# Order of the per-head HGRN2 recurrence work on the tensor engine: score matmuls, value transposes and initial-state products

A Trainium2 kernel in raw Bass, reviewed for correctness before it was run.

## The reference

~~~python
import jax, jax.numpy as jnp
from jax import lax
import numpy as np
D_MODEL = 2048
BATCH = 1
SEQ = 256
DEPTH = 1
DEC_BATCH = 8
DEC_SEQ = 8
PAST_LEN = 2048
PAGE_SIZE = 128
MIX_WIDTH = D_MODEL
POOL_WIDTH = MIX_WIDTH // 2
POOL_WINDOWS = (2, 4, 8, 16)
POOL_GROUPS = len(POOL_WINDOWS)
POOL_GROUP_DIM = POOL_WIDTH // POOL_GROUPS
POOL_CACHE = max(POOL_WINDOWS) - 1
HG_WIDTH = MIX_WIDTH - POOL_WIDTH
HG_HEAD_DIM = 128
HG_HEADS = HG_WIDTH // HG_HEAD_DIM
CHUNK = 16
D_FF = ((8 * D_MODEL // 3 + 255) // 256) * 256
IN_COLS = POOL_WIDTH + 4 * HG_WIDTH
EPS = 1e-6
kernel_name = "hybrid_pool_hgrn2_decode_step"
def rms_norm(x, g):
    x32 = x.astype(jnp.float32)
    y = x32 * lax.rsqrt(jnp.mean(x32 * x32, axis=-1, keepdims=True) + EPS)
    return (y * g.astype(jnp.float32)).astype(x.dtype)
def pool_mix(u, prev, pos0, w_pool, pool_scale):
    B, T, _ = u.shape
    full = jnp.concatenate([prev.astype(u.dtype), u], axis=1)
    cs = jnp.cumsum(full.astype(jnp.float32), axis=1)
    cs = jnp.concatenate([jnp.zeros((B, 1, POOL_WIDTH), jnp.float32), cs], axis=1)
    end = cs[:, POOL_CACHE + 1:]
    pos = pos0 + jnp.arange(T)
    means = []
    for gi, w in enumerate(POOL_WINDOWS):
        sl = slice(gi * POOL_GROUP_DIM, (gi + 1) * POOL_GROUP_DIM)
        start = cs[:, POOL_CACHE + 1 - w:POOL_CACHE + 1 - w + T, sl]
        cnt = jnp.minimum(pos + 1, w).astype(jnp.float32)[None, :, None]
        means.append((end[..., sl] - start) / cnt)
    pooled = jnp.concatenate(means, axis=-1) - u.astype(jnp.float32)
    pooled = pooled.reshape(B, T, POOL_GROUPS, POOL_GROUP_DIM)
    out = jnp.einsum('btgc,gcd->btgd', pooled, w_pool.astype(jnp.float32))
    out = out.reshape(B, T, POOL_WIDTH) * pool_scale.astype(jnp.float32)
    return out.astype(u.dtype), full[:, -POOL_CACHE:]
def hgrn2_recurrence(q, k, v, logf, S0):
    B, T, H, K = q.shape
    V = v.shape[-1]
    pad = (-T) % CHUNK
    n = (T + pad) // CHUNK
    def prep(a):
        a = jnp.pad(a.astype(jnp.float32), ((0, 0), (0, pad), (0, 0), (0, 0)))
        return a.reshape(B, n, CHUNK, H, a.shape[-1]).transpose(1, 0, 3, 2, 4)
    qs, ks, vs, gs = prep(q), prep(k), prep(v), prep(logf)
    causal = jnp.tril(jnp.ones((CHUNK, CHUNK), bool))[:, :, None]
    def step(S, inp):
        qc, kc, vc, gc = inp
        b = jnp.cumsum(gc, axis=2)
        diff = b[:, :, :, None, :] - b[:, :, None, :, :]
        decay = jnp.exp(jnp.where(causal, diff, -jnp.inf))
        scores = jnp.einsum('bhtk,bhsk,bhtsk->bhts', qc, kc, decay)
        o = (jnp.einsum('bhts,bhsv->bhtv', scores, vc)
             + jnp.einsum('bhtk,bhkv->bhtv', qc * jnp.exp(b), S))
        b_last = b[:, :, -1:, :]
        S = (jnp.exp(b_last[:, :, 0, :])[..., None] * S
             + jnp.einsum('bhsk,bhsv->bhkv', kc * jnp.exp(b_last - b), vc))
        return S, o
    S, o = lax.scan(step, S0.astype(jnp.float32), (qs, ks, vs, gs))
    o = o.transpose(1, 0, 3, 2, 4).reshape(B, n * CHUNK, H, V)[:, :T]
    return o, S
def run_group(x, pool_prev, S_prev, pos0, lbs, norm1, w_in, w_pool, pool_scale,
              hg_norm, w_o, norm2, w_gate, w_up, w_down, norm_f):
    B, T, _ = x.shape
    pools, states = [], []
    for l in range(DEPTH):
        h = rms_norm(x, norm1[l])
        z = h @ w_in[l]
        u, q, f, i, g = jnp.split(
            z, [POOL_WIDTH, POOL_WIDTH + HG_WIDTH, POOL_WIDTH + 2 * HG_WIDTH,
                POOL_WIDTH + 3 * HG_WIDTH], axis=-1)
        pool_out, pool_new = pool_mix(u, pool_prev[l], pos0, w_pool[l], pool_scale[l])
        lb = lbs[l]
        forget = lb + (1.0 - lb) * jax.nn.sigmoid(f.astype(jnp.float32))
        logf = jnp.log(forget)
        k_in = 1.0 - forget
        q_f = jax.nn.silu(q.astype(jnp.float32))
        heads = lambda a: a.reshape(B, T, HG_HEADS, HG_HEAD_DIM)
        o, S_new = hgrn2_recurrence(heads(q_f), heads(k_in), heads(i), heads(logf), S_prev[l])
        o = o * lax.rsqrt(jnp.mean(o * o, axis=-1, keepdims=True) + EPS)
        o = o * hg_norm[l].astype(jnp.float32).reshape(HG_HEADS, HG_HEAD_DIM)
        o = o.reshape(B, T, HG_WIDTH) * jax.nn.silu(g.astype(jnp.float32))
        mix = jnp.concatenate([pool_out, o.astype(x.dtype)], axis=-1) @ w_o[l]
        x = x + mix
        h2 = rms_norm(x, norm2[l])
        x = x + (jax.nn.silu(h2 @ w_gate[l]) * (h2 @ w_up[l])) @ w_down[l]
        pools.append(pool_new)
        states.append(S_new.astype(S_prev.dtype))
    return rms_norm(x, norm_f), jnp.stack(pools), jnp.stack(states)
def setup_inputs(seed: int = 0) -> dict:
    key = jax.random.key(seed)
    ks = jax.random.split(key, 20)
    nrm = lambda k, s, sc: jax.random.normal(k, s, jnp.float32) * sc
    return {
        "x_prompt": nrm(ks[0], (BATCH, SEQ, D_MODEL), 1.0),
        "x_sample": nrm(ks[1], (DEC_BATCH, DEC_SEQ, D_MODEL), 1.0),
        "cache_pool": nrm(ks[2], (DEPTH, DEC_BATCH, POOL_CACHE, POOL_WIDTH), 1.0),
        "state_hgrn": nrm(ks[3], (DEPTH, DEC_BATCH, HG_HEADS, HG_HEAD_DIM, HG_HEAD_DIM), 0.3),
        "lb_param": nrm(ks[4], (DEPTH + 1, HG_WIDTH), 0.1),
        "norm1": 1.0 + nrm(ks[5], (DEPTH, D_MODEL), 0.02),
        "w_in": nrm(ks[6], (DEPTH, D_MODEL, IN_COLS), D_MODEL ** -0.5),
        "w_pool": nrm(ks[7], (DEPTH, POOL_GROUPS, POOL_GROUP_DIM, POOL_GROUP_DIM), POOL_GROUP_DIM ** -0.5),
        "pool_scale": 1.0 + nrm(ks[8], (DEPTH, POOL_WIDTH), 0.02),
        "hg_norm": 1.0 + nrm(ks[9], (DEPTH, HG_WIDTH), 0.02),
        "w_o": nrm(ks[10], (DEPTH, MIX_WIDTH, D_MODEL), MIX_WIDTH ** -0.5),
        "norm2": 1.0 + nrm(ks[11], (DEPTH, D_MODEL), 0.02),
        "w_gate": nrm(ks[12], (DEPTH, D_MODEL, D_FF), D_MODEL ** -0.5),
        "w_up": nrm(ks[13], (DEPTH, D_MODEL, D_FF), D_MODEL ** -0.5),
        "w_down": nrm(ks[14], (DEPTH, D_FF, D_MODEL), D_FF ** -0.5),
        "norm_f": 1.0 + nrm(ks[15], (D_MODEL,), 0.02),
    }
def reference(x_prompt, x_sample, cache_pool, state_hgrn, lb_param, norm1, w_in, w_pool,
              pool_scale, hg_norm, w_o, norm2, w_gate, w_up, w_down, norm_f):
    lbs = jnp.cumsum(jax.nn.softmax(lb_param.astype(jnp.float32), axis=0), axis=0)
    weights = (norm1, w_in, w_pool, pool_scale, hg_norm, w_o, norm2, w_gate, w_up, w_down, norm_f)
    pool_zero = jnp.zeros((DEPTH, BATCH, POOL_CACHE, POOL_WIDTH), x_prompt.dtype)
    state_zero = jnp.zeros((DEPTH, BATCH, HG_HEADS, HG_HEAD_DIM, HG_HEAD_DIM), state_hgrn.dtype)
    y_prompt, pool_state_prompt, hgrn_state_prompt = run_group(
        x_prompt, pool_zero, state_zero, 0, lbs, *weights)
    y_sample, pool_state_sample, hgrn_state_sample = run_group(
        x_sample, cache_pool, state_hgrn, PAST_LEN, lbs, *weights)
    return (y_prompt, y_sample, pool_state_prompt, hgrn_state_prompt, pool_state_sample, hgrn_state_sample)
_drawn_inputs = setup_inputs
def setup_inputs(seed=0):
    import zlib
    import numpy as np
    out = dict(_drawn_inputs(seed))
    spreads = {}
    factors = {'pool_scale': 5.481, 'hg_norm': 7.692, 'norm2': 4.665, 'norm_f': 2.739}
    for name, (base, spread) in spreads.items():
        noise = np.random.default_rng([zlib.crc32(name.encode()), seed]).standard_normal(out[name].shape)
        drawn = base * np.exp(spread * noise) if base else spread * noise
        out[name] = __import__('jax').numpy.asarray(drawn.astype(out[name].dtype))
    for name, factor in factors.items():
        out[name] = (out[name] * factor).astype(out[name].dtype)
    return out
~~~

## The kernel before

This version passed the check below.

Parts that the change does not touch are left out, as marked.

~~~python
from contextlib import ExitStack
import concourse.bass as bass
from concourse import mybir
F32 = mybir.dt.float32
F32R = mybir.dt.float32r
BF16 = mybir.dt.bfloat16
U32 = mybir.dt.uint32
ALU = mybir.AluOpType
ACT = mybir.ActivationFunctionType
MUL, ADD, SUB = ALU.mult, ALU.add, ALU.subtract
P = 128
D = 2048
KD = D // P
HD = D // 2
TP, NB, TS = 256, 8, 8
NS = NB * TS
HB, HS = NB // 2, NS // 2
N = TP + NS
CH = 128
NC = TP // CH
PW = 1024
WINDOWS = (2, 4, 8, 16)
NG = len(WINDOWS)
GC = PW // NG
CACHE = max(WINDOWS) - 1
HEADS = 8
FF = 5632
KF = FF // P
BLOCKS = 4
KB = KF // BLOCKS
EPS = 1e-6
LP, LS = 7, 3
PARAMS = (("norm1", KD), ("norm2", KD), ("norm_f", KD), ("lb_param", 2 * HEADS),
          ("pool_scale", PW // P), ("hg_norm", HEADS))
C_ID = 0
C_MP = C_ID + P
C_MS = C_MP + LP * P
C_BM = C_MS + LS * (NS // 2)
C_IC = C_BM + NB // 2
C_END = C_IC + NG * 16
# ... lines 41 to 45 left out
PER_BLOCK = 2 * KB + KD
PUTS = LP + LS + 2
# ... lines 48 to 65 left out
def hybrid_kernel(nc, x_prompt, x_sample, cache_pool, state_hgrn, lb_param, norm1, w_in, w_pool, pool_scale,
# ... lines 67 to 75 left out
    with ctx:
        def keep(name, shape, dt=F32):
            return ctx.enter_context(nc.sbuf_tensor(name, shape, dt))
        def region(stack, tensors):
            return [stack.enter_context(nc.sbuf_tensor(n, s, d)) for n, s, d in tensors]
# ... lines 81 to 83 left out
        def sem(name):
            return ctx.enter_context(nc.semaphore(name))
# ... lines 86 to 125 left out
        UW = CACHE + TP + NB * (CACHE + TS)
# ... lines 127 to 142 left out
        bank = [ctx.enter_context(nc.psum_tensor(f"bank{i}", [P, 512], F32)) for i in range(8)]
# ... lines 144 to 169 left out
        zf_sig, f_ready, prod_ready, zq_sig, q_ready, qr_ready, kx_ready = (
            sem(n) for n in ("zf_sig", "f_ready", "prod_ready", "zq_sig", "q_ready",
                             "qr_ready", "kx_ready"))
        v_tr, k_tr, vt_ready, kt_ready, vm_ready, sc_mm, sc_put, put_go = (
            sem(n) for n in ("v_tr", "k_tr", "vt_ready", "kt_ready", "vm_ready", "sc_mm", "sc_put", "put_go"))
        v_thrice, k_thrice, v3_lo, k3_lo = (sem(n) for n in ("v_thrice", "k_thrice", "v3_lo", "k3_lo"))
        st_mm, s1_ready, s2_ready, s2_stored, sdec_ready, sn_mm, sn_ready, sn_stored = (
            sem(n) for n in ("st_mm", "s1_ready", "s2_ready", "s2_stored", "sdec_ready", "sn_mm", "sn_ready", "sn_stored"))
        o_mm, o_read, ostat_mm, ostd, orec, odiag, obc_mm, on_ready, mh_hi_s, mh_lo_s = (
            sem(n) for n in ("o_mm", "o_read", "ostat_mm", "ostd", "orec", "odiag", "obc_mm", "on_ready", "mh_hi_s",
                             "mh_lo_s"))
        g_sig, g_act, osum, gated, gm_hi, gm_lo = (
# ... lines 182 to 189 left out
        def after(eng, semaphore, value):
            if not isinstance(value, int) or value > 0:
                eng.wait_ge(semaphore, value)
        RMS_AT = 9
        AHEAD = 8
# ... lines 195 to 197 left out
        HALF = ((0, 8), (8, 16))
        HALF_D = ((0, 8), (8, KB))
        Y_DVE = ((0, slice(0, 512)), (0, slice(512, 1024)), (1, slice(0, 1024)), (1, slice(1024, D)), (2, slice(0, D)))
        Y_ACT = ((0, slice(1024, D)),)
# ... lines 202 to 206 left out
        def prod_in(level, which):
            m = (N if level < LS else TP) // 2 ** (level + 1)
            return tl[level][:, 0:m, which:which + 1].rearrange("p (m a) q -> p m (a q)", a=2)
        def right_half(ap, level):
            return ap.rearrange("p (m a j) -> p m a j", a=2, j=2 ** level)[:, :, 1, :]
        def load_params(eng, some, signal):
            at = 0
            for name, rows in PARAMS:
                if (name, rows) in some:
                    src = param_of[name]
                    src = src.rearrange("(r p) -> r p", p=P) if name == "norm_f" else src.rearrange("l (r p) -> (l r) p", p=P)
                    eng.dma_start(prow[at:at + rows, :], src).then_inc(signal, 16)
                at += rows
        def load_x(eng, half, i):
            cols = slice(half * HD, (half + 1) * HD)
            rows, src = (P, x_prompt[0, i * P:(i + 1) * P, cols]) if i < 2 else (NS, x_sample.rearrange("b t d -> (b t) d")[:, cols])
            eng.dma_start(xt[0:rows, i, cols], src).then_inc(x_loaded[half][i], 16)
        @block.sync
        def _(sp):
# ... lines 226 to 245 left out
            load(3, 1, win_v, (0, KD), 3 * P)
            with sp.Fori(2, (H0 // 2)) as i:
                for k in range(2):
                    load(2 * i + k, k, win_v, (0, KD), (2 * i + k) * P)
            with sp.Fori(0, HEADS // 2) as i:
                for k in range(2):
                    for j, part in enumerate((2, 1, 3)):
                        load(H0 + 6 * i + 3 * k + j, (3 * k + j) % 2, win_v, (0, KD),
                             part * PW + (2 * i + k) * P)
            with sp.Fori(0, HEADS // 2) as i:
# ... lines 256 to 275 left out
        def _(pe):
            def unit(n, par_, rhs, halves=HALF, between=(None, None), tile_wait=None,
                     after_tile=None):
                after(pe, unit_read, n - 1)
                last_k = halves[1][1] - 1
                for p, (k0, k1) in enumerate(halves):
                    pe.wait_ge(hi_ready, 2 * n + p + 1)
                    pe.wait_ge(lo_ready, 2 * n + p + 1)
                    for k in range(k0, k1):
                        if tile_wait is not None:
                            tile_wait(k)
                        r_hi, r_lo = rhs(k)
                        cols = slice(k * P, (k + 1) * P)
                        out = zb[par_][:, 0:N]
                        pe.matmul(out, whi[:, par_, cols], r_hi, start=(k == 0), stop=False)
                        pe.matmul(out, whi[:, par_, cols], r_lo, start=False, stop=False)
                        last = pe.matmul(out, wlo[:, par_, cols], r_hi, start=False, stop=(k == last_k))
                        if k == k1 - 1:
                            last.then_inc(piece_used, 1)
                        if after_tile is not None:
                            after_tile(k)
                    if between[p] is not None:
                        between[p]()
            def a_rhs(k):
                return a_hi[:, k, :], a_lo[:, k, :]
            def m_rhs(k):
# ... lines 302 to 306 left out
            def token_stats(out_bank, parts, which, signal):
                for i, (t0, t1) in enumerate(((0, P), (P, TP), (TP, N))):
                    for src in parts:
                        last = pe.matmul(out_bank[0:t1 - t0, i:i + 1], src[:, t0:t1], meanc[:, which:which + 1],
                                         start=src is parts[0], stop=src is parts[-1])
                last.then_inc(signal, 1)
            def to_all(out_bank, signal):
# ... lines 314 to 317 left out
            def x_transposes(k):
                if k % (KD // 2) == 0:
                    for i in range(3):
                        pe.wait_ge(x_loaded[k // (KD // 2)][i], 16)
                b4 = (SA, SB, SC, TV)[k % 4]
                if k >= 4:
                    pe.wait_ge((xres_act, alo_ready)[k % 2], (k // 2 - 1, k - 3)[k % 2])
                pe.transpose(b4[:, 0:P], xt[:, 0, k * P:(k + 1) * P], ident)
                pe.transpose(b4[:, P:TP], xt[:, 1, k * P:(k + 1) * P], ident)
                pe.transpose(b4[:, TP:N], xt[0:NS, 2, k * P:(k + 1) * P], ident[0:NS, 0:NS]).then_inc(xt_t, 1)
            pe.wait_ge(ident_loaded, 16)
            pe.wait_ge(norm1_loaded, 16)
            pe.transpose(TK[:, 0:KD], prow[0:KD, :], ident[0:KD, 0:KD]).then_inc(par_t, 1)
            for k in range(AHEAD):
                x_transposes(k)
            def x_tile(k):
                if k + AHEAD < KD:
                    x_transposes(k + AHEAD)
                if k == 2:
                    pe.wait_ge(par_loaded, 16 * (len(PARAMS) - 1))
                    pe.transpose(TK[:, P:P + n_par], prow, ident[0:n_par, 0:n_par]).then_inc(par_t, 1)
                pe.wait_ge(ahi_ready, k + 1)
                pe.wait_ge(alo_ready, k + 1)
# ... lines 341 to 344 left out
            def cache_tiles(g):
                pe.wait_ge(cache_loaded, 16)
                after(pe, cache_in, g)
                for c in range(2):
                    cols = slice((2 * g + c) * P, (2 * g + c + 1) * P)
                    last = pe.transpose(OT[:, c * P:c * P + NB * CACHE], cache_t[:, cols],
                                        ident[0:NB * CACHE, 0:NB * CACHE])
                last.then_inc(cache_tr, 1)
            def pool_states(g):
                pe.wait_ge(tails_ready, g + 1)
                after(pe, st_copied, g)
                for c in range(2):
                    pe.transpose(TK[0:NB * CACHE, c * P:(c + 1) * P], tails[:, c, 0:NB * CACHE], ident)
                    last = pe.transpose(TK[0:CACHE, TP + c * P:TP + (c + 1) * P], tails[:, c, NB * CACHE:], ident)
                last.then_inc(st_tr, 1)
            def pool_product(g):
                pe.wait_ge(wp_loaded, 16)
                pe.wait_ge(pooled_ready, g + 1)
                for ct, bk in enumerate((SA, SB)):
                    if g >= 1:
                        pe.wait_ge(mp_lo_s, 2 * (g - 1) + ct + 1)
                    for kc in range(2):
                        last = pe.matmul(bk[:, 0:N], wp[:, g, kc, ct * P:(ct + 1) * P], pooled[:, kc, :],
                                         start=(kc == 0), stop=(kc == 1))
                    last.then_inc(pool_mm, 1)
            for g in range(NG):
                def first(g=g):
                    cache_tiles(g)
                    if g >= 1:
                        pool_states(g - 1)
                def third(g=g):
                    if g >= 1:
                        pool_product(g - 1)
                if g == 0:
                    unit(U0, 0, a_rhs, between=(None, first), tile_wait=x_tile)
                else:
                    unit(U0 + 2 * g, 0, a_rhs, between=(first, None))
                def spread_rms(k):
                    if k == RMS_AT:
                        rms_first()
                unit(U0 + 2 * g + 1, 1, a_rhs, between=(None, third), after_tile=spread_rms if g == 0 else None)
            def sample_thrice(bk, rep):
                for i in range(2):
                    last = pe.transpose(bk[0:3 * HS, TP + i * P:TP + (i + 1) * P], rep[:, i * 3 * HS:(i + 1) * 3 * HS],
                                        ident)
                return last
            def rec_scores(r):
                pe.wait_ge(kx_ready, (LP + 1) * (r + 1))
                pe.wait_ge(k_thrice, r + 1)
                after(pe, k3_lo, r)
                pe.transpose(TK[:, 0:P], kx[LP][:, 0:P], ident)
                pe.transpose(TK[:, P:TP], kx[LP][:, P:TP], ident)
                sample_thrice(TK, k_rep).then_inc(k_tr, 1)
                pe.wait_ge(unit_read, H0 + 3 * r + 3)
                pe.wait_ge(v_thrice, r + 1)
                after(pe, ostd, r)
                pe.transpose(TV[:, 0:P], vv[:, 0:P], ident)
                pe.transpose(TV[:, P:TP], vv[:, P:TP], ident)
                sample_thrice(TV, v_rep).then_inc(v_tr, 1)
                pe.wait_ge(q_ready, r + 1)
                pe.wait_ge(qr_ready, (LP + 1) * (r + 1))
                after(pe, s2_ready, r)
                after(pe, sn_ready, r)
                def level(bk, at, l):
                    for c in range(NC):
                        last = pe.matmul(bk[:, at + c * 64:at + c * 64 + 64].rearrange("p (m j) -> p m j", j=2 ** l),
                                         kx[l][:, c * CH:(c + 1) * CH], right_half(qr[l][:, c * CH:(c + 1) * CH], l),
                                         start=True, stop=True)
                    return last
                for l in range(4, LP):
                    last = level(SC, (l - 4) * P, l)
                last.then_inc(sc_mm, 1)
                for c in range(NC):
                    pe.matmul(SA[:, c * CH:(c + 1) * CH], kx[0][:, c * CH:(c + 1) * CH], qq[:, c * CH:(c + 1) * CH],
                              start=True, stop=True)
                last = pe.matmul(SA[0:NS, TP:N], kx[0][:, TP:N], qq[:, TP:N], start=True, stop=True)
                for l in range(LS):
                    last = pe.matmul(SA[0:NS, N + 32 * l:N + 32 * l + 32].rearrange("p (m j) -> p m j", j=2 ** l),
                                     kx[l][:, TP:N], right_half(qr[l][:, TP:N], l), start=True, stop=True)
                last.then_inc(sc_mm, 1)
                for l in range(4):
                    last = level(SB, l * P, l)
                last.then_inc(sc_mm, 1)
            def rec_s0(r, b):
                if b == 0:
                    pe.wait_ge(s0_loaded, 16 * (r + 1))
                    after(pe, on_ready, r)
                t = slice(TP + b * TS, TP + (b + 1) * TS)
                pe.matmul(OT[:, t], s0[:, b, :], qr[LS][:, t], start=(b == 0), stop=False)
            def rec_state(r):
                pe.wait_ge(vt_ready, r + 1)
                pe.wait_ge(kt_ready, r + 1)
                pe.wait_ge(sc_put, PUTS * r + LP - 4)
                for c in range(NC):
                    last = pe.matmul(SC[:, c * P:(c + 1) * P], kt[:, c, :], vt[:, c, :], start=True, stop=True)
                last.then_inc(st_mm, 1)
            def rec_out(r):
                pe.wait_ge(s1_ready, r + 1)
                pe.wait_ge(sc_put, PUTS * (r + 1))
                pe.matmul(OT[:, 0:CH], vt[:, 0, :], sc[:, 0, :], start=False, stop=False)
                pe.matmul(OT[:, CH:TP], vt[:, 1, :], sc[:, 1, :], start=False, stop=False)
                pe.matmul(OT[:, CH:TP], s1[:, :], qr[LP][:, CH:TP], start=False, stop=False)
                pe.matmul(OT[:, TP:N], vt[0:NS, 2, :], scs[:, :], start=False, stop=True).then_inc(o_mm, 1)
                pe.wait_ge(vm_ready, r + 1)
                pe.wait_ge(k3_lo, r + 1)
                for i, bk in enumerate((SA, SB)):
                    last = pe.matmul(bk[:, :].rearrange("p (b v) -> p b v", v=P), k3[:, i, :], vm[:, i, :, :],
                                     start=True, stop=True)
                last.then_inc(sn_mm, 1)
            def rec_stat(r):
                pe.wait_ge(o_read, 2 * (r + 1))
                token_stats(TV, (osq,), 1, ostat_mm)
            def rec_bcast(r):
                pe.wait_ge(odiag, r + 1)
                to_all(OT, obc_mm)
            def window(n, par_, r, extra=(None, None), last=False):
                def at(f):
                    return (lambda: f(r)) if r is not None else None
                unit(n, par_, a_rhs, between=(at(rec_scores) if r is not None else extra[0], at(rec_state)))
                def s0_part(k):
                    if k < NB:
                        rec_s0(r, k)
                unit(n + 1, 1 - par_, a_rhs, between=(at(rec_out), at(rec_stat)),
                     after_tile=s0_part if r is not None else None)
                unit(n + 2, par_, a_rhs, between=(extra[1], at(rec_bcast) if not last else None))
            window(H0, 0, None, (lambda: pool_states(NG - 1), lambda: pool_product(NG - 1)))
            window(H0 + 3, 1, 0)
            with pe.Fori(0, (HEADS - 2) // 2) as i:
                window(H0 + 6 + 6 * i, 0, 2 * i + 1)
                window(H0 + 9 + 6 * i, 1, 2 * i + 2)
            window(G0, 0, HEADS - 1, last=True)
            def last_bcast(k):
                if k == 4:
                    rec_bcast(HEADS - 1)
            unit(G0 + 3, 1, a_rhs, after_tile=last_bcast)
            with pe.Fori(0, (HEADS - 4) // 2) as i:
                for k in range(2):
                    unit(G0 + 4 + 2 * i + k, k, a_rhs)
            def m_tile(k):
                if k == 0:
                    pe.wait_ge(mp_lo_s, HEADS)
                if k >= HEADS:
                    pe.wait_ge(gm_hi, k - HEADS + 1)
                    pe.wait_ge(gm_lo, k - HEADS + 1)
            unit(O0, 0, m_rhs, tile_wait=m_tile)
            unit(O0 + 1, 1, m_rhs)
            with pe.Fori(1, KD // 2) as i:
                for k in range(2):
                    unit(O0 + 2 * i + k, k, m_rhs)
            def a2_tile(k):
                pe.wait_ge(h2_hi, k + 1)
                pe.wait_ge(h2_lo, k + 1)
            def rms_second():
                pe.wait_ge(x1_acc, KD)
                token_stats(TV, (acc,), 0, stat_mm)
            def rms_second_all():
                pe.wait_ge(rms_diag, 2)
                to_all(TK, rms_bcast)
            def ffn(b, first, final):
                n0 = F0 + PER_BLOCK * b
                if first:
                    def spread_second(k):
                        if k == 1:
                            rms_second_all()
                    unit(n0, 0, a_rhs, between=(rms_second, None), tile_wait=a2_tile)
                    unit(n0 + 1, 1, a_rhs, after_tile=spread_second)
                with pe.Fori(1 if first else 0, KB) as j:
                    unit(n0 + 2 * j, 0, a_rhs)
                    unit(n0 + 2 * j + 1, 1, a_rhs)
                nd = n0 + 2 * KB
                def h_tile(k):
                    pe.wait_ge(hid_hi, KB * b + k + 1)
                    pe.wait_ge(hid_lo, KB * b + k + 1)
                def y_tiles(j, par_):
                    def go():
# ... lines 520 to 522 left out
                        for i, (t0, t1) in enumerate(((0, P), (P, TP), (TP, N))):
                            last = pe.transpose(bk[0:t1 - t0, i * P:(i + 1) * P], x2g[:, par_, t0:t1], ident)
                        last.then_inc(y_tr, 1)
                    return go
                unit(nd, 0, h_rhs, HALF_D, tile_wait=h_tile)
                unit(nd + 1, 1, h_rhs, HALF_D, between=(None, y_tiles(0, 0) if final else None))
                if final:
                    for k in range(2):
                        unit(nd + 2 + k, k, h_rhs, HALF_D, between=(None, y_tiles(1 + k, 1 - k)))
                with pe.Fori(2 if final else 1, KD // 2) as j:
                    for k in range(2):
                        unit(nd + 2 * j + k, k, h_rhs, HALF_D,
                             between=(None, y_tiles(2 * j + k - 1, 1 - k) if final else None))
                if final:
                    pe.wait_ge(x2_acc, KD - 1)
                    pe.wait_ge(last_sq, 1)
                    token_stats(TV, (acc, sq), 0, stat_mm)
                    y_tiles(KD - 1, 1)()
            ffn(0, True, False)
            with pe.Fori(1, BLOCKS - 1) as b:
                ffn(b, False, False)
            ffn(BLOCKS - 1, False, True)
        @block.scalar
        def _(act):
# ... lines 547 to 559 left out
            def square(half, i):
                rows, at = (P if i < 2 else NS), 2 * i + half
                act.wait_ge(x_loaded[half][i], 16)
                after(act, ss_ready, 3 * half + i)
                act.activation(junk[0:rows, :], xt[0:rows, i, half * HD:(half + 1) * HD], ACT.Square,
                               accum_out=stat[0:rows, at:at + 1]).then_inc(ss_ready, 1)
            for i in range(2):
                square(0, i)
            act.wait_ge(par_ready, 1)
            for k in range(KD):
                act.wait_ge(xt_t, k + 1)
                bk = (SA, SB, SC, TV)[k % 4]
                act.activation(a_hi[:, k, :], bk[:, 0:N], ACT.Copy, scale=pcol("norm1", k)).then_inc(ahi_ready, 1)
                if k % 2 == 0:
# ... lines 574 to 589 left out
            def cache_copy(g):
# ... lines 591 to 593 left out
                for c in range(2):
                    seqs = uu[:, g % 2, c, CACHE + TP:UW].rearrange("p (b t) -> p b t", b=NB)[:, :, 0:CACHE]
                    last = act.activation(seqs, OT[:, c * P:c * P + NB * CACHE].rearrange("p (b t) -> p b t", b=NB),
                                          ACT.Copy)
                last.then_inc(cache_in, 1)
            def tail_copy(g):
                act.wait_ge(unit_read, U0 + 2 * g + 2)
                after(act, st_tr, g)
                for c in range(2):
                    row = uu[:, g % 2, c, :]
                    act.activation(tails[:, c, 0:NB * CACHE].rearrange("p (b t) -> p b t", b=NB),
                                   row[:, CACHE + TP:UW].rearrange("p (b t) -> p b t", b=NB)[:, :, TS:TS + CACHE],
                                   ACT.Copy)
                    last = act.activation(tails[:, c, NB * CACHE:], row[:, TP:TP + CACHE], ACT.Copy)
                last.then_inc(tails_ready, 1)
            def state_copy(g):
                act.wait_ge(st_tr, g + 1)
                act.activation(st_s[:, g * TP:(g + 1) * TP], TK[0:NB * CACHE, 0:TP], ACT.Copy)
                act.activation(st_p[:, g * TP:(g + 1) * TP], TK[0:CACHE, TP:2 * TP], ACT.Copy).then_inc(st_copied, 1)
            def pool_hi(g):
# ... lines 614 to 627 left out
            def forget(h):
                act.wait_ge(unit_read, H0 + 3 * h + 1)
                after(act, q_ready, h)
                act.activation(sgm[:, :], zf[:, :], ACT.Sigmoid).then_inc(zf_sig, 1)
# ... lines 632 to 636 left out
            def sigmoid_q(h):
                act.wait_ge(unit_read, H0 + 3 * h + 2)
                act.wait_ge(f_ready, h + 1)
                act.activation(sgm[:, :], zq[:, :], ACT.Sigmoid).then_inc(zq_sig, 1)
            def rec_tokens(r):
# ... lines 642 to 644 left out
                act.activation(k3[:, :, :], TK[0:3 * HS, TP:TP + 2 * P].rearrange("p (i v) -> p i v", i=2), ACT.Copy)\
                   .then_inc(kt_ready, 1)
                act.wait_ge(v_tr, r + 1)
                act.activation(vt[:, 0:2, :], TV[:, 0:TP].rearrange("p (c v) -> p c v", c=2), ACT.Copy)
                for i in range(2):
                    rows = slice(i * HS, (i + 1) * HS)
                    act.activation(vt[rows, 2, :], TV[rows, TP + i * P:TP + (i + 1) * P], ACT.Copy)
                act.activation(v3[:, :, :], TV[0:3 * HS, TP:TP + 2 * P].rearrange("p (i v) -> p i v", i=2), ACT.Copy)\
                   .then_inc(vt_ready, 1)
            def rec_squares(r):
                act.wait_ge(o_mm, r + 1)
                after(act, on_ready, r)
                act.activation(osq[:, :], OT[:, 0:N], ACT.Square).then_inc(o_read, 1)
                act.activation(osb[:, :], OT[:, 0:N], ACT.Copy).then_inc(o_read, 1)
            def load_s0(h):
                act.wait_ge(o_mm, h)
                act.wait_ge(sdec_ready, h)
                act.dma_start(s0[:, :, :], state_hgrn[0, :, bass.ds(h, 1), :, :].rearrange("b o k v -> k (b o) v"))\
                   .then_inc(s0_loaded, 16)
            def rec_stores(r):
                act.wait_ge(s2_ready, r + 1)
# ... lines 666 to 670 left out
            def rec_std(r):
                act.wait_ge(ostat_mm, r + 1)
                after(act, odiag, r)
                act.activation(stat[:, 6:8], TV[:, 0:2], ACT.Identity, bias=epst[:, 0:1])
                act.activation(stat[0:NS, 8:9], TV[0:NS, 2:3], ACT.Identity, bias=epst[0:NS, 0:1])
                act.activation(stat[:, 0:2], TV[:, 0:2], ACT.Sqrt, bias=epst[:, 0:1])
                act.activation(stat[0:NS, 2:3], TV[0:NS, 2:3], ACT.Sqrt, bias=epst[0:NS, 0:1]).then_inc(ostd, 1)
            def rec_hi(r):
                act.wait_ge(on_ready, r + 1)
                act.activation(bh_hi[:, r, :], on[:, :], ACT.Copy).then_inc(mh_hi_s, 1)
            def gate(h):
                gate_sigmoid(h)
                gate_split(h)
            def gate_sigmoid(h):
                act.wait_ge(unit_read, G0 + h + 1)
                act.activation(sgm[:, :], zf[:, :], ACT.Sigmoid).then_inc(g_sig, 1)
            def gate_split(h):
                act.wait_ge(gated, h + 1)
                act.activation(bh_hi[:, h, :], go[:, :], ACT.Copy).then_inc(gm_hi, 1)
            def window(n, par_, h, r):
                split_hi(n + 1, 1 - par_)
                rec_tokens(r)
                forget(h) if h is not None else gate(0)
                split_hi(n + 2, par_)
                rec_squares(r)
                if h is not None:
                    load_s0(r + 1)
                rec_stores(r)
# ... lines 699 to 717 left out
            act.wait_ge(sc_zero, 1)
            act.dma_start(s0[:, :, :], state_hgrn[0, :, 0, :, :].rearrange("b k v -> k b v")).then_inc(s0_loaded, 16)
            window(H0 + 3, 1, 1, 0)
            with act.Fori(0, (HEADS - 2) // 2) as i:
# ... lines 722 to 733 left out
            def h2_part(j):
                act.wait_ge(unit_read, O0 + j + 1)
                act.activation(a_hi[:, j, :], x1[:, j, :], ACT.Copy, scale=pcol("norm2", j)).then_inc(h2_hi, 1)
            with act.Fori(0, KD // 2) as i:
# ... lines 738 to 740 left out
            def silu(n):
                act.wait_ge(unit_read, n + 1)
                act.activation(sg[:, :], zg[:, :], ACT.Silu).then_inc(gate_act, 1)
            def hidden_hi(c, j):
                act.wait_ge(hid_ready, c + 1)
                act.activation(h_hi[:, j, :], hid[:, :], ACT.Copy).then_inc(hid_hi, 1)
            def ffn(b, first, final):
# ... lines 748 to 753 left out
                if first:
# ... lines 755 to 758 left out
                    act.activation(stat[:, 0:2], TV[:, 0:2], ACT.Sqrt, bias=epst[:, 0:1])
                    act.activation(stat[0:NS, 2:3], TV[0:NS, 2:3], ACT.Sqrt, bias=epst[0:NS, 0:1]).then_inc(rms_std, 1)
                    silu(n0)
                    split_hi(n0 + 2, 0)
# ... lines 763 to 767 left out
                def y_part(j, par_):
                    act.wait_ge(unit_read, nd + j + 1)
                    after(act, y_tr, j - 1)
                    act.activation(x2g[:, par_, :], x2[:, par_, :], ACT.Copy, scale=pcol("norm_f", j))\
# ... lines 772 to 821 left out
        def _(dve):
# ... lines 823 to 913 left out
            def u_part(ft):
# ... lines 915 to 920 left out
                dve.tensor_tensor(row[:, CACHE + TP:UW].rearrange("p (b t) -> p b t", b=NB)[:, :, CACHE:CACHE + TS],
                                  zb[c][:, TP:N].rearrange("p (b t) -> p b t", b=NB),
                                  rbc[:, TP:N].rearrange("p (b t) -> p b t", b=NB), MUL).then_inc(unit_read, 1)
            def pool_means(g):
                win = (wa, wb, wa, wb)[g]
# ... lines 926 to 941 left out
            def pool_lo(g):
                for ct, bk in enumerate((SA, SB)):
                    j = 2 * g + ct
                    dve.wait_ge(mp_hi_s, j + 1)
                    dve.scalar_tensor_tensor(out=bp_lo[:, j, :], in0=bk[:, 0:N], scalar=pcol("pool_scale", j),
                                             in1=bp_hi[:, j, :].bitcast(F32), op0=MUL, op1=SUB).then_inc(mp_lo_s, 1)
            for g in range(NG):
                if g >= 1:
# ... lines 950 to 1030 left out
            def rec_rms(r):
                dve.wait_ge(ostd, r + 1)
                after(dve, obc_mm, r)
                dve.reciprocal(stat[:, 3:6], stat[:, 0:3]).then_inc(orec, 1)
# ... lines 1035 to 1038 left out
            def rec_norm(r):
                dve.wait_ge(obc_mm, r + 1)
                after(dve, mh_hi_s, r)
                dve.scalar_tensor_tensor(out=on[:, :], in0=osb[:, :], scalar=pcol("hg_norm", r), in1=OT[:, 0:N],
                                         op0=MUL, op1=MUL).then_inc(on_ready, 1)
            def rec_lo(r):
                dve.wait_ge(mh_hi_s, r + 1)
# ... lines 1046 to 1049 left out
            def gate_read(n, par_):
                scaled(n, par_, zf[:, :]).then_inc(unit_read, 1)
            def gate_apply(h):
                after(dve, gm_lo, h)
# ... lines 1054 to 1060 left out
            def window(n, par_, h, r):
                split_lo(n + 1, 1 - par_)
                if r is not None:
                    rec_scores(r)
                    rec_sample_lo(r)
                scaled(n, par_, zf[:, :]).then_inc(unit_read, 1)
                if r is not None:
                    rec_state(r)
# ... lines 1069 to 1076 left out
                if h is not None:
                    products(h)
                    scaled(n + 1, 1 - par_, zq[:, :]).then_inc(unit_read, 1)
                else:
                    gate(n + 1, 1 - par_, 1)
# ... lines 1082 to 1086 left out
                if h is not None:
# ... lines 1088 to 1091 left out
                    out, src = thrice(v_rep, zb[par_])
                    dve.tensor_tensor(out, src, thrice(v_rep, rbc)[1], MUL).then_inc(v_thrice, 1)
                    scaled(n + 2, par_, vv[:, :]).then_inc(unit_read, 1)
                else:
                    gate(n + 2, par_, 2)
# ... lines 1097 to 1114 left out
            with dve.Fori(0, KD // 2) as i:
                for k in range(2):
                    j = 2 * i + k
                    split_lo(O0 + 1 + j, 1 - k)
                    done(O0 + j)
                    dve.tensor_tensor(x1[:, j, :], x1[:, j, :], zb[k][:, 0:N], ADD).then_inc(unit_read, 1)
                    dve.wait_ge(h2_hi, j + 1)
                    dve.scalar_tensor_tensor(out=a_lo[:, j, :], in0=x1[:, j, :], scalar=pcol("norm2", j),
                                             in1=a_hi[:, j, :].bitcast(F32), op0=MUL, op1=SUB).then_inc(h2_lo, 1)
            def ffn(b, first, final):
                n0 = F0 + PER_BLOCK * b
                def up(n, c, j):
                    scaled(n, 1, zu[:, :]).then_inc(unit_read, 1)
                    dve.wait_ge(unit_read, n + 1)
                    dve.wait_ge(gate_act, c + 1)
                    dve.tensor_tensor(hid[:, :], zu[:, :], sg[:, :], MUL).then_inc(hid_ready, 1)
                    dve.wait_ge(hid_hi, c + 1)
                    split_rest(h_lo[:, j, :], hid[:, :], h_hi[:, j, :]).then_inc(hid_lo, 1)
                def pair(j, halves):
                    n = n0 + 2 * j
                    split_lo(n + 1, 1)
                    scaled(n, 0, zg[:, :]).then_inc(unit_read, 1)
                    split_lo(n + 2, 0, halves)
                    up(n + 1, KB * b + j, j)
                if first:
# ... lines 1140 to 1146 left out
                    rms_row(2)
                    scaled(n0, 0, zg[:, :]).then_inc(unit_read, 1)
                    split_lo(n0 + 2, 0)
                    up(n0 + 1, 0, 0)
# ... lines 1151 to 1154 left out
                def down(j, par_):
                    done(nd + j)
                    if final:
                        after(dve, x2_acc, j - 1)
                        after(dve, x2_scaled, j - 1)
                        dve.tensor_tensor(x2[:, par_, :], x1[:, j, :], zb[par_][:, 0:N], ADD).then_inc(unit_read, 1)
                    else:
                        dve.tensor_tensor(x1[:, j, :], x1[:, j, :], zb[par_][:, 0:N], ADD).then_inc(unit_read, 1)
                def down_pair(j):
                    split_lo(nd + 2 * j + 1, 1, HALF_D)
# ... lines 1165 to 1179 left out
            ffn(BLOCKS - 1, False, True)
            dve.wait_ge(unit_read, F0 + PER_BLOCK * BLOCKS)
            dve.wait_ge(x2_acc, KD - 1)
            dve.tensor_tensor(sq[:, :], x2[:, 1, :], x2[:, 1, :], MUL).then_inc(last_sq, 1)
# ... lines 1184 to 1195 left out
        def _(pool):
# ... lines 1197 to 1205 left out
            for g, w in enumerate(WINDOWS):
                pool.wait_ge(unit_read, U0 + 2 * g + 2)
                pool.wait_ge(cache_in, g + 1)
                after(pool, pooled_ready, g)
# ... lines 1210 to 1222 left out
            def rec_sample(r):
                pool.wait_ge(s0_loaded, 16 * (r + 1))
                pool.wait_ge(prod_ready, LP * (r + 1))
                after(pool, sn_stored, 16 * r)
                decay = tl[LS][:, TP // TS // 2:N // TS // 2, 1:3].unsqueeze(3).to_broadcast([P, NB // 2, 2, P])
                pool.tensor_tensor(sn[:, :, :].rearrange("p (m a) v -> p m a v", a=2),
                                   s0[:, :, :].rearrange("p (m a) v -> p m a v", a=2), decay, MUL).then_inc(sdec_ready, 1)
                pool.wait_ge(v3_lo, r + 1)
                after(pool, sn_mm, r)
# ... lines 1232 to 1291 left out
            with pool.Fori(0, KD) as j:
                pool.wait_ge(unit_read, O0 + j + 1)
                pool.tensor_tensor(sq[:, :], x1[:, j, :], x1[:, j, :], MUL).then_inc(x1_sq, 1)
                pool.wait_ge(x1_sq, j + 1)
# ... lines 1296 to 1301 left out
            def x2_squares(j, k):
                pool.wait_ge(unit_read, nd + j + 1)
                pool.tensor_tensor(sq[:, :], x2[:, k, :], x2[:, k, :], MUL).then_inc(x2_sq, 1)
                pool.wait_ge(x2_sq, j + 1)
# ... lines 1306 to 1311 left out
INS = ["x_prompt", "x_sample", "cache_pool", "state_hgrn", "lb_param", "norm1", "w_in", "w_pool", "pool_scale",
       "hg_norm", "w_o", "norm2", "w_gate", "w_up", "w_down", "norm_f"]
OUTS = [(1, TP, D), (NB, TS, D), (1, 1, CACHE, PW), (1, 1, HEADS, P, P), (1, NB, CACHE, PW), (1, NB, HEADS, P, P)]
def kernel(**inputs):
# ... lines 1316 to 1321 left out
    args = [nc.dram_tensor(n, a.shape, mybir.dt.from_np(a.dtype), kind="ExternalInput").ap() for n, a in arrays.items()]
    args += [nc.dram_tensor(f"out_{i}", s, F32, kind="ExternalOutput").ap() for i, s in enumerate(OUTS)]
# ... lines 1324 to 1327 left out
~~~

## The change

The score matmuls of a head depend only on the decayed keys and queries, so the change issues them right after the key transposes and moves the value transposes behind them. The score banks SA and SB were last used by the pool product, so a wait on `mp_lo_s` takes over the ordering that the value waits used to give there. The eight products with the incoming sample states, formerly spread over the tiles of the next projection unit, now run as one block at the head of `rec_out`.

~~~diff
--- before.py
+++ after.py
@@ -394,14 +394,9 @@
                 after(pe, k3_lo, r)
                 pe.transpose(TK[:, 0:P], kx[LP][:, 0:P], ident)
                 pe.transpose(TK[:, P:TP], kx[LP][:, P:TP], ident)
                 sample_thrice(TK, k_rep).then_inc(k_tr, 1)
-                pe.wait_ge(unit_read, H0 + 3 * r + 3)
-                pe.wait_ge(v_thrice, r + 1)
-                after(pe, ostd, r)
-                pe.transpose(TV[:, 0:P], vv[:, 0:P], ident)
-                pe.transpose(TV[:, P:TP], vv[:, P:TP], ident)
-                sample_thrice(TV, v_rep).then_inc(v_tr, 1)
+                pe.wait_ge(mp_lo_s, HEADS)
                 pe.wait_ge(q_ready, r + 1)
                 pe.wait_ge(qr_ready, (LP + 1) * (r + 1))
                 after(pe, s2_ready, r)
                 after(pe, sn_ready, r)
@@ -424,22 +419,29 @@
                 last.then_inc(sc_mm, 1)
                 for l in range(4):
                     last = level(SB, l * P, l)
                 last.then_inc(sc_mm, 1)
-            def rec_s0(r, b):
-                if b == 0:
-                    pe.wait_ge(s0_loaded, 16 * (r + 1))
-                    after(pe, on_ready, r)
-                t = slice(TP + b * TS, TP + (b + 1) * TS)
-                pe.matmul(OT[:, t], s0[:, b, :], qr[LS][:, t], start=(b == 0), stop=False)
+                pe.wait_ge(unit_read, H0 + 3 * r + 3)
+                pe.wait_ge(v_thrice, r + 1)
+                after(pe, ostd, r)
+                pe.transpose(TV[:, 0:P], vv[:, 0:P], ident)
+                pe.transpose(TV[:, P:TP], vv[:, P:TP], ident)
+                sample_thrice(TV, v_rep).then_inc(v_tr, 1)
+            def rec_s0(r):
+                pe.wait_ge(s0_loaded, 16 * (r + 1))
+                after(pe, on_ready, r)
+                for b in range(NB):
+                    t = slice(TP + b * TS, TP + (b + 1) * TS)
+                    pe.matmul(OT[:, t], s0[:, b, :], qr[LS][:, t], start=(b == 0), stop=False)
             def rec_state(r):
                 pe.wait_ge(vt_ready, r + 1)
                 pe.wait_ge(kt_ready, r + 1)
                 pe.wait_ge(sc_put, PUTS * r + LP - 4)
                 for c in range(NC):
                     last = pe.matmul(SC[:, c * P:(c + 1) * P], kt[:, c, :], vt[:, c, :], start=True, stop=True)
                 last.then_inc(st_mm, 1)
             def rec_out(r):
+                rec_s0(r)
                 pe.wait_ge(s1_ready, r + 1)
                 pe.wait_ge(sc_put, PUTS * (r + 1))
                 pe.matmul(OT[:, 0:CH], vt[:, 0, :], sc[:, 0, :], start=False, stop=False)
                 pe.matmul(OT[:, CH:TP], vt[:, 1, :], sc[:, 1, :], start=False, stop=False)
@@ -460,13 +462,9 @@
             def window(n, par_, r, extra=(None, None), last=False):
                 def at(f):
                     return (lambda: f(r)) if r is not None else None
                 unit(n, par_, a_rhs, between=(at(rec_scores) if r is not None else extra[0], at(rec_state)))
-                def s0_part(k):
-                    if k < NB:
-                        rec_s0(r, k)
-                unit(n + 1, 1 - par_, a_rhs, between=(at(rec_out), at(rec_stat)),
-                     after_tile=s0_part if r is not None else None)
+                unit(n + 1, 1 - par_, a_rhs, between=(at(rec_out), at(rec_stat)))
                 unit(n + 2, par_, a_rhs, between=(extra[1], at(rec_bcast) if not last else None))
             window(H0, 0, None, (lambda: pool_states(NG - 1), lambda: pool_product(NG - 1)))
             window(H0 + 3, 1, 0)
             with pe.Fori(0, (HEADS - 2) // 2) as i:
~~~

## The check

The check is the build for the chip, then a run in the instruction-level simulator with its race detector on. The run must end, and the outputs must be finite and agree with the reference within bounds. The ways it can end:

A. it passes
B. a data race: two accesses to the same memory (SBUF, PSUM or DRAM) that nothing orders, a PSUM bank conflict among them
C. a semaphore race: a wait that different increments can meet, or an increment or clear that is not ordered with a wait and can change what the wait sees
D. deadlock or hang: instructions wait on each other for ever, whether the build finds the cycle, the simulator stops, or the run times out
E. NaN or inf turns up in an output or on the way
F. wrong values: finite, but they differ from the reference by more than the check allows
G. a read of memory that was never written or still holds another tile's data, or an access out of bounds
H. the build refuses the kernel: no space, an operand or instruction that the hardware rules do not allow, or a check of the builder such as low-precision accumulation
I. the chip stops the program with an error

## The review, before the run

The change touches only the PE stream. The questions are which orderings the moved waits used to supply, and whether the later `v_tr` closes a cycle.

**SA, SB, SC before the scores.**
- The waits on `unit_read` (`H0 + 3 * r + 3`), `v_thrice` and `ostd` no longer precede the score matmuls.
- For r = 0, SA and SB were last written by `pool_product(NG - 1)`, inside unit H0+2. They are read by `pool_hi` on ACT and then `pool_lo` on DVE.
- `pool_lo` increments `mp_lo_s` twice per group, so 4 × 2 = 8 = `HEADS`, and it waits on `mp_hi_s` first. `pe.wait_ge(mp_lo_s, HEADS)` therefore covers both readers. Later heads meet it at once, and no other visible code increments it.
- SC was last used by the x transposes. Its ACT reads precede the forget-gate work behind `kx_ready`.
- For r ≥ 1, `s2_ready >= r` covers the state reads of SC, and `sn_ready >= r` covers the sample-state reads of SA and SB. `rec_out(r-1)` already waited `sc_put >= PUTS * r`, which is all 12 puts per head.

**TV.** The value transposes keep their three waits and only run later. The `v3_lo` read of TV finishes before `vm_ready`, which `rec_out` awaits before `rec_stat` rewrites TV.

**vv and v_rep rewritten by DVE.** `sc_mm` no longer implies that the value transposes are done. DVE rewrites vv and v_rep from unit n+2, while the transposes sit between the halves of unit n. Completion of unit n+2 orders the rewrite.

**kx and qr rewritten.** New kx comes from unit n, whose second half follows all of `rec_scores(r)`. New qr needs q from unit n+1. `rec_s0` and `rec_out` both sit before that unit's second half, so the `qr[LS]` and `qr[LP]` reads are finished.

**kt, vt, k3, v3.** ACT rewrites them after `k_tr` or `v_tr` of head r. PE issues those after `rec_state(r-1)` and `rec_out(r-1)`, the last readers of kt, vt and k3; for v3, `rec_out(r-1)` awaited `vm_ready`.

**OT accumulation.** `start=(b == 0)` is still the first OT matmul of the head. It clears the bank's written-bits. The seven other sample slices and the prompt columns find clear bits and overwrite, as the Trainium skill's PSUM page describes. The sample columns then accumulate under `vt[0:NS, 2, :]`. Formerly b = 0..7 ran on tiles 0..7, also before `rec_out`, so the OT order is unchanged. `on_ready` and `s0_loaded` still precede the first write. `load_s0` waits on `o_mm`, so s0 is not overwritten early.

**Cycles.** `v_tr(r)` now also depends on `mp_lo_s`, `q_ready`, `qr_ready`, `s2_ready(r)` and `sn_ready(r)`.
- DVE: its window runs `rec_scores(r)` before `rec_sample_lo(r)`. The former was already behind those waits through `sc_mm`.
- ACT: `rec_tokens(r)` now blocks longer. `sigmoid_q(r)` belongs to the previous window, and `split_hi(n + 1)` comes before `rec_tokens`. Unit n's own weight halves were split earlier.
- Pool: `rec_sample(r)` waits on `v3_lo`, which depends on `qr_ready` for the same head. If Pool made qr for head r after that wait, the engines would lock. The Pool schedule is not shown. qr feeds the scores and q arrives a unit before v, so qr first is the natural order.
- For r = 0, `pool_lo(NG - 1)` must not sit behind ACT's `rec_tokens(0)`. `pool_product(NG - 1)` is one window earlier, so this is very likely fine.

**Counts.** `k_tr`, `v_tr` and `o_mm` stay at 1 per head and `sc_mm` at 3, in the same bank order SC, SA, SB. The last window (r = 7) waits `unit_read >= H0 + 24`, all units through the last v.

**Build and numerics.** Shapes and operands are unchanged. `after_tile` defaults to None, and `window` with r None never calls `rec_out`. The arithmetic of each sum is the same.

Least trust: the longer chain to `v_tr`, against the Pool order of qr and `rec_sample`.

A 0.87, B 0.04, C 0.01, D 0.05, E 0.005, F 0.01, G 0.005, H 0.005, I 0.005.

Forecast: A

## The result

The version passed the check. It also gave the right result on a Trainium2 chip.

## An earlier try

An earlier version of this change failed with a data race:

~~~text
PsumBankConflict: PSUM bank conflict (core 0): PE WRITE(bank2) and the earlier Activation READ(bank2) both use PSUM bank 2, partitions 0-31, and nothing orders them: the earlier instruction is Activation instruction #103 and engine PE is only synchronized with Activation instructions through #102. Two engines may not access one 2048-byte PSUM bank within the same 32-partition quadrant at the same time, reads included and whether or not their bytes overlap (here partitions 0-127 on Activation and 0-127 on PE): the bank is one single-ported RAM per partition and the hardware does not arbitrate. On trn2 the NEFF runs to completion and NRT reports TRAINIUM_NC_ERROR_TYPE_PSUM_COLLISION (NRT_EXEC_COMPLETED_WITH_ERR, code 1004), a colliding read can return corrupted data and a colliding Activation or DVE write is mostly dropped; measured for every pairing of a PE write, an Activation read or write and a DVE read or write in one block, clean across quadrants and across banks. Order the two with a semaphore wait, or put them on different banks. (neuron-cc's scheduler fences such pairs, in a pass concourse does not run; Tile serializes the accesses to each PSUM bank.)
[cut]
~~~

From that version to this one:

~~~diff
--- before.py
+++ after.py
@@ -389,18 +389,19 @@
                                         ident)
                 return last
             def rec_scores(r):
                 pe.wait_ge(kx_ready, (LP + 1) * (r + 1))
                 pe.wait_ge(k_thrice, r + 1)
                 after(pe, k3_lo, r)
                 pe.transpose(TK[:, 0:P], kx[LP][:, 0:P], ident)
                 pe.transpose(TK[:, P:TP], kx[LP][:, P:TP], ident)
                 sample_thrice(TK, k_rep).then_inc(k_tr, 1)
+                pe.wait_ge(mp_lo_s, HEADS)
                 pe.wait_ge(q_ready, r + 1)
                 pe.wait_ge(qr_ready, (LP + 1) * (r + 1))
                 after(pe, s2_ready, r)
                 after(pe, sn_ready, r)
                 def level(bk, at, l):
                     for c in range(NC):
                         last = pe.matmul(bk[:, at + c * 64:at + c * 64 + 64].rearrange("p (m j) -> p m j", j=2 ** l),
                                          kx[l][:, c * CH:(c + 1) * CH], right_half(qr[l][:, c * CH:(c + 1) * CH], l),
                                          start=True, stop=True)
~~~

## Which parts matter

Each of these was run through the same check:

- the change without its part at lines 398 to 403 (from `pe.wait_ge(unit_read, H0 + 3 * r + 3)`) of the kernel before: failed with a data race ("PsumBankConflict: PSUM bank conflict (core 0): PE WRITE(bank5) and the earlier Activation READ(bank5) both use PSUM bank 5, partitions 0-31, and nothing orders them: the earlier instruction is Activation instruction #113 and engine PE is only synchronized with Activation instructions through #104. Two engines may not access one 2048-byte PSUM bank within the same 32-partition quadrant at the same time, reads included and whether or not their bytes overlap (here partitions 0-95 on Activation and 0-127 on PE): the bank is one single-ported RAM per partitio")

## Why

The version passed the check, and a Trainium2 chip gave the right result. The shown evidence decides one place and leaves the others to a reading of the code.

**Score banks at the first head.** `pool_product(NG - 1)` writes SA and SB. ACT appears to read them in `pool_hi`, whose body is left out. DVE reads them in `pool_lo`, which waits on `mp_hi_s` and ends each tile with `.then_inc(mp_lo_s, 1)`. That makes two increments per group, 4 × 2 = 8 = `HEADS`. So `pe.wait_ge(mp_lo_s, HEADS)` stands behind the last DVE read, and behind the ACT read DVE had waited for.

The other waits left ahead of the scores do not reach that far. The unit around head 0 starts with `after(pe, unit_read, n - 1)`, with n = `H0 + 3`. It requires only `H0 + 2`, while the moved wait required `H0 + 3`.

The earlier try lacked only this one line and failed. PE wrote bank 2 while synchronised with Activation through #102, and nothing ordered the write after the read of that bank by Activation #103. The binding of names to banks is left out. That bank 2 is SA or SB is inferred, because the line that cured it orders the readers of those two.

**What the moved waits used to give.** The run without the part at lines 398 to 403 kept the old value transposes and their waits ahead of the scores. It lacked the `mp_lo_s` wait and issued the value transposes a second time after the scores. There PE was synchronised with Activation through #104, which is past #103 if the unchanged ACT code numbers alike. This fits the reading that the moved waits on `unit_read` and `v_thrice` had ordered the pool readers by accident.

That run failed for another reason. A PE write to bank 5, which fits the second transposes, was not ordered after an ACT read of partitions 0-95, which is 3 × `HS` and fits the read of `TV[0:3 * HS, ...]` in `rec_tokens`. Nothing asks PE to wait for that read before it repeats the write. So the run shows that the two halves of the move belong together. It does not test the `mp_lo_s` wait alone.

**Later heads.** `mp_lo_s` stays at 8, so the new wait orders nothing new. `after(pe, s2_ready, r)` and `after(pe, sn_ready, r)` still precede the scores. `rec_out` of the previous head, r - 1, waited for `sc_put` at `PUTS * r`, which is 12 puts per head.

**TV.** The value transposes moved with all three of their waits, `after(pe, ostd, r)` among them. That wait keeps them off the statistics ACT reads in `rec_std`. `rec_bcast` of the head before also waits on `odiag`, which appears to follow `ostd` through `rec_rms`, so whether losing the wait would leave that read unordered is open (not run).

**OT and s0.** `rec_out` now begins with `rec_s0(r)`, so `start=(b == 0)` is still the first OT write of the head. By the Trainium skill's PSUM page, this write clears the written-bits of the bank in the quadrants it writes, and later matmuls without the flag overwrite where the bit is clear. The old form ran the eight products on tiles 0 to 7, also before `between[0]`, so the order of sums is unchanged. Calling `rec_s0` between the two prompt `vt` products and the `s1` product would clear their bits, and the `s1` product would then replace the second of them (not run). `load_s0` waits on `o_mm`, which PE raises after its own last read of `s0`, and on `sdec_ready`, which follows Pool's read.

**Deadlock.** `v_tr` now stands behind `q_ready` and `qr_ready`. The pass shows that no cycle arises. The Pool and DVE lines that would prove it by reading are left out. No run isolates the `rec_s0` move.

## On a chip

By the Trainium skill's PSUM page, the chip does not arbitrate two engines on one bank and quadrant, and raises an error when two such accesses collide, with wrong data possible near the edge of the overlap even without the error. Whether a missing order shows on a chip therefore depends on timing, while the race detector's report printed above rests on what orders the two accesses. Here a chip run also gave the right result, but nothing shown says how the failing earlier try behaves on a chip.

## The review in hindsight

The forecast was right. The deciding step was the count on the score banks: "`pool_lo` increments `mp_lo_s` twice per group, so 4 × 2 = 8 = `HEADS`", followed by the finding that `mp_hi_s` brings the ACT reader in as well. The earlier try, which lacked only that line, failed with a PSUM bank conflict, so the review examined the place on which the result turned.

It put the least trust in "the longer chain to `v_tr`, against the Pool order of qr and `rec_sample`". That was a fair doubt given the omitted Pool lines, and the pass closed it.

One small gap: the review says the moved waits no longer precede the scores, but does not count what the remaining ones reach. `after(pe, unit_read, n - 1)` gives `H0 + 2` against the former `H0 + 3`. That comparison suggests from the printed code that the new wait is needed, and not merely sufficient; the earlier try shows it.

## What to carry to other kernels

When work is moved ahead of a wait, list every buffer that the wait was ordering, including buffers it does not name: here waits for the value path appear to have also covered the pool readers of the score banks. Check that the moved work waits, directly or through a chain, for the last reader of each such buffer on every engine, and count each semaphore to the value that this reader leaves. Check the first trip separately, because `after(...)` with a count of zero waits for nothing and the previous phase may still hold the bank. For PSUM, the conflict message makes this a question of bank and quadrant, reads included, and not of overlapping addresses.
